# A change to a kernel

A Trainium2 kernel in Tile. Each change is traced through the code before it is run; then its result is given, and at the end why.

## The inputs

From the reference program:

~~~python
D_MODEL = 1024
BATCH = 1
SEQ = 256
DEPTH = 2
GRID_W = 64
MEM_LEN = 256
HEAD_DIM = 64
Q_BLOCK = 128
ROPE_THETA = 10000.0
LN_EPS = 1e-5
RMS_EPS = 1e-6
NA_HEADS = 4
NA_ROWS = 8
NA_COLS = 16
GQA_HEADS = 8
GQA_KV_HEADS = 2
GQA_GROUP = GQA_HEADS // GQA_KV_HEADS
MLA_HEADS = 4
MLA_Q_RANK = 256
MLA_KV_RANK = 128
MLA_NOPE = 64
MLA_ROPE = 32
MLA_V = 64
N_BRANCH = 3
A_WIDTH = NA_HEADS * HEAD_DIM
B_WIDTH = GQA_HEADS * HEAD_DIM
C_WIDTH = MLA_HEADS * MLA_V
IN_SPLITS = (A_WIDTH, A_WIDTH, A_WIDTH,
             B_WIDTH, GQA_KV_HEADS * HEAD_DIM, GQA_KV_HEADS * HEAD_DIM,
             MLA_Q_RANK, MLA_KV_RANK, MLA_ROPE,
             N_BRANCH * D_MODEL)
IN_COLS = sum(IN_SPLITS)
MEM_HEADS = 4
MEM_HEAD_DIM = D_MODEL // MEM_HEADS
D_FF = ((8 * D_MODEL // 3 + 127) // 128) * 128
N_EXPERTS = 8
TOP_K = 2
N_DENSE = (DEPTH + 1) // 2
N_MOE = DEPTH // 2
ALPHA = (2 * DEPTH) ** 0.25
BETA = (8 * DEPTH) ** -0.25
ATT_HEADS = D_MODEL // HEAD_DIM
MAX_REACH = 2048
def setup_inputs(seed=0):
    out = dict(first_inputs(seed))
    for name, value in second_inputs(seed + 1).items():
        if name != "x":
            out[name + "_2"] = value
    return out
def setup_inputs(seed=0):
    import zlib
    import numpy as np
    out = dict(_drawn_inputs(seed))
    spreads = {}
    factors = {'na_rpb': 2.83,
     'gqa_q_norm': 8.0,
     'gqa_k_norm': 8.0,
     'mla_q_norm': 4.377,
     'mla_kv_norm': 3.814,
     'ssm_a_re_2': 200.0,
     'ssm_glu_b_2': 8.0,
     'ssm_a_im_2': 30.76,
     'ssm_log_dt_2': 34.648,
     'ssm_b_re_2': 42.792,
     'ssm_b_im_2': 42.856,
     'ssm_c_re_2': 43.44,
     'ssm_c_im_2': 42.568}
    for name, (base, spread) in spreads.items():
        noise = np.random.default_rng([zlib.crc32(name.encode()), seed]).standard_normal(out[name].shape)
        drawn = base * np.exp(spread * noise) if base else spread * noise
        out[name] = jnp.asarray(drawn.astype(out[name].dtype))
    for name, factor in factors.items():
        out[name] = (out[name] * factor).astype(out[name].dtype)
    return out
~~~

## The kernel

This version passes the check below. Parts that the changes do not touch are left out, as marked.

~~~python
import math
from contextlib import ExitStack, contextmanager, nullcontext
import numpy as np
import concourse.bass as bass
import concourse.tile as tile
from concourse import mybir
from concourse.bass import ds, ts
F32 = mybir.dt.float32
F32R = mybir.dt.float32r
I32 = mybir.dt.int32
BF16 = mybir.dt.bfloat16
AF = mybir.ActivationFunctionType
ALU = mybir.AluOpType
AX = mybir.AxisListType
PSUM = bass.MemoryType.PSUM
P = 128
T = 256
D = 1024
DEPTH = 2
ALPHA = (2 * DEPTH) ** 0.25
LN_EPS = 1e-5
RMS_EPS = 1e-6
D_FF = 2816
NE = 8
NEG = -1e30
RAW, WHL, LNF = 6, 4, 2
QB = "naqk"
MSHARE, ESHARE = 0, 3
OSHARE = 0
PGA = False
# ... lines 31 to 44 stand in the diff
GXW = 1
GSAT = (4, 5)
SP = (4, 4, 4, 6)
SSMAT = (1, 2, 3, 4, 5, 6, 7)
SSMC = (1, 4)
XR, RR = 4, 2
ER, EX, EL, EY = 3, 1, 5, 24
EARLY = ([(0, i) for i in range(4, 9)] + [(ER, i) for i in range(5)] + [(EL, 0), (EL, 1)],
         [(EX, 16), (EX, 17), (0, EY)])
def AFF(nc):
    return nc.gpsimd
def ROTE(nc):
    return nc.vector
def SSE(nc):
    return nc.gpsimd
def NRM(nc):
    return nc.vector
HT = 128
C_LNG, C_LNB = 0, 56
C_MQ, C_MKV = 112, 116
C_PRE = 118
C_PSC = 134
C_D, C_GB = 150, 154
C_N = 158
class Cat:
    def __init__(self, *xs):
        self.at = [(x, k) for x in xs for k in range(x[0].shape[1])]
    def __getitem__(self, i):
        return _CatPart(self, i)
class _CatPart:
    def __init__(self, cat, i):
        self.cat, self.i = cat, i
    def __getitem__(self, key):
        x, k = self.cat.at[key[1]]
        return x[self.i][(key[0], k) + tuple(key[2:])]
class Net:
    def __init__(self, ctx, tc, I):
        self.tc, self.nc, self.I = tc, tc.nc, I
        nc = self.nc
        E = ctx.enter_context
        self.const = E(tc.tile_pool(name="const", bufs=1))
        self.rawpool, self.rawat = E(tc.tile_pool(name="raw", bufs=RAW)), dict(tag="raw")
        self.wh = E(tc.tile_pool(name="wh", bufs=WHL))
        self.wl = E(tc.tile_pool(name="wl", bufs=WHL))
        self.keep = E(tc.tile_pool(name="keep", bufs=1))
        self.act = None
        self.sm = E(tc.tile_pool(name="sm", bufs=2))
        self.pm = E(tc.tile_pool(name="pm", bufs=3, space=PSUM))
        self.pt = E(tc.tile_pool(name="pt", bufs=2, space=PSUM))
        self.ready = {}
        self.turn = self.share = self.spare = 0
        self.after = None
        self.step = None
        self.ring, self.ringat = None, -1
        self.cst = {}
        for n in ("ident", "pp"):
            t = self.const.tile(list(I[n].shape), F32, name=n)
            nc.sync.dma_start(t, I[n])
            self.cst[n] = t
        self.ident = self.cst["ident"]
        self.pp = self.cst["pp"]
    @contextmanager
    def phase(self, name):
        with self.tc.tile_pool(name=name, bufs=1, reuse_waits="tile") as p:
            old, self.act = self.act, p
            yield p
            self.act = old
    def mmps(self, name="ps", tag="ps"):
        return self.pm.tile([P, 512], F32, tag=tag, name=name, bufs={"ps": 3, "sc": 2, "pv": 1}[tag])
    def tps(self, name="tp"):
        return self.pt.tile([P, 512], F32, tag="tp", name=name)
    def bcast(self, row, n, tag, bufs=1):
        t = self.keep.tile([P, n], F32, tag=tag, name=tag, bufs=bufs)
        self.rowload(t, row)
        return t
    def rsqrt(self, out, var, n, eps, scale=1.0):
# ... lines 121 to 123 left out
        v.tensor_scalar(ve, var, scale, eps, op0=ALU.mult, op1=ALU.add)
# ... lines 125 to 127 left out
        for _ in range(3):
# ... lines 129 to 134 left out
    def fetch(self, src, name="w"):
        k, n = src.shape
        raw = None
# ... lines 138 to 140 left out
        if raw is None:
# ... lines 142 to 146 left out
    def wtile(self, src, name="w"):
# ... lines 148 to 150 left out
        raw = self.ready.pop((src.tensor.name, src.offset), None)
        if raw is None:
# ... lines 153 to 155 left out
        after = None
# ... lines 157 to 159 left out
        queue = self.tc.issue_after(after.ins) if after else nullcontext()
        H = self.wh.tile([P, kb, n], F32R, tag="wh", name=f"{name}_h")
        L = self.wl.tile([P, kb, n], F32R, tag="wl", name=f"{name}_l")
# ... lines 163 to 172 left out
    def split(self, src, H, L, scale=None):
        nc = self.nc
        if scale is None:
            ins = nc.scalar.copy(H, src)
            nc.vector.tensor_tensor(L, src, H.bitcast(F32), op=ALU.subtract)
        else:
            ins = nc.scalar.activation(H, src, AF.Copy, scale=scale)
            nc.vector.scalar_tensor_tensor(L, src, scale, H.bitcast(F32), op0=ALU.mult, op1=ALU.subtract)
        return ins
    def mm3(self, ps, sH, sL, mH, mL, first, last, skip=False):
        mm = self.nc.tensor.matmul
        mm(ps, sH, mH, start=first, stop=False, skip_group_check=skip)
        mm(ps, sL, mH, start=False, stop=False, skip_group_check=skip)
        mm(ps, sH, mL, start=False, stop=last, skip_group_check=skip)
    def xT(self, kb, tag, bufs=1):
# ... lines 188 to 190 left out
        H = pool.tile([P, kb, T], F32R, tag=tag + "h", name=tag + "h", bufs=bufs)
        L = pool.tile([P, kb, T], F32R, tag=tag + "l", name=tag + "l", bufs=bufs)
        return H, L
    def lin_tok(self, x, w, c0, n, evac, name="w", tag="ps", lag=False):
# ... lines 195 to 197 left out
        ps = [self.mmps(tag=tag) for _ in range(2)]
# ... lines 199 to 204 left out
        for a in steps:
            H, L = self.wtile(w[a * P:min(kb, a + 2) * P, c0:c0 + n], name)
            go(0, a, H, L)
            if a in tail:
                late.append((1, a, H, L))
# ... lines 210 to 226 left out
    def feat_mm(self, x, w, c0, outs, name="w", bank=False):
        n = len(outs) - 1
        kb = w.shape[0] // P
        for a in range(0, kb, 4):
            b = min(kb, a + 4)
            H, L = self.wtile(w[a * P:b * P, c0:c0 + P * len(outs)], name)
# ... lines 233 to 236 left out
    def transpose_to(self, src, x, k0, half, nblk, gcol=None, bcol=None, scale=None):
        nc = self.nc
        xH, xL = x
        for a in range(0, nblk, 4):
# ... lines 241 to 247 left out
            if gcol is None:
                self.split(src3, hh, ll, scale)
            elif bcol is None:
                for k in range(a, b):
                    self.evacuated = self.split(src3[:, k - a], hh[:, k - a], ll[:, k - a], gcol[:, k:k + 1])
            else:
                f = self.sm.tile([P, 4, P], F32, tag="lnf", name="lnf", bufs=LNF)
                for k in range(a, b):
                    g, o = gcol[:, k:k + 1], bcol[:, k:k + 1]
                    if k - a < 3:
                        self.evacuated = nc.scalar.activation(f[:, k - a], src3[:, k - a], AF.Identity, scale=g,
                                                              bias=o)
# ... lines 260 to 266 left out
    def ln_stats(self, r, st=None):
# ... lines 268 to 271 left out
        if st is None:
# ... lines 273 to 278 left out
    def ln_scale(self, r, rs, nb):
        self.nc.scalar.activation(r[:, :512], r[:, :512], AF.Identity, scale=rs, bias=nb)
        self.nc.vector.tensor_scalar(r[:, 512:], r[:, 512:], rs, nb, op0=ALU.mult, op1=ALU.add)
    def layer_norm(self, r, idx, half, x):
        _, rs, nb = self.ln_stats(r)
        self.ln_scale(r, rs, nb)
        self.transpose_to(r, x, 0, half, 8, self.pp[:, C_LNG + 8 * idx:], self.pp[:, C_LNB + 8 * idx:])
    def affine(self, rs, idx, hs):
        v = self.nc.vector
        for c in range(2):
            sl = ts(c, 512)
            g = self.bcast(self.I["lng"][idx, sl], 512, "lngt")
            b = self.bcast(self.I["lnb"][idx, sl], 512, "lnbt")
            for r, h in zip(rs, hs):
                AFF(self.nc).tensor_tensor(h[:, sl], r[:, sl], g, op=ALU.mult)
                AFF(self.nc).tensor_tensor(h[:, sl], h[:, sl], b, op=ALU.add)
    def rowload(self, t, row):
        src = bass.AP(tensor=row.tensor, offset=row.offset, ap=[[0, P], [1, t.shape[-1]]])
        self.nc.sync.dma_start(t, src)
    def rtile(self):
        return self.keep.tile([P, D], F32, tag="rt", name="rt", bufs=2)
# ... lines 300 to 323 left out
    def residual(self, x, w, idx):
        r = self.residual_sum(x, w)
        xo = self.xT(8, "x")
        for t in range(2):
            self.layer_norm(r[t], idx, t, xo)
        self.affine(r, idx, self.h)
        return xo
    def att_scores(self, q, k):
        ps = self.mmps("sc", "sc")
# ... lines 333 to 337 left out
    def att_probs(self, ps, scale, bias=None, pr=None):
        nc, v = self.nc, self.nc.vector
        if pr is None:
# ... lines 341 to 345 left out
        if bias is not None:
            for i in range(2):
                v.tensor_tensor_reduce(pr[:, i], src[:, i], bias[:, i], scale, -3e38, op0=ALU.add, op1=ALU.max,
                                       accum_out=mx[:, i:i + 1])
            src, scale = pr, 1.0
        else:
            v.tensor_reduce(mx, src, axis=AX.X, op=ALU.max)
        v.tensor_scalar(ng, mx, -scale, None, op0=ALU.mult)
        for i in range(2):
            nc.scalar.activation(pr[:, i], src[:, i], AF.Exp, scale=scale, bias=ng[:, i:i + 1],
# ... lines 356 to 360 left out
    def att_pT(self, pr, parts=None):
# ... lines 362 to 367 left out
        if parts:
            pT = [self.act.tile([P, 2, T], F32R, tag=n, name=n, bufs=4) for n in parts]
            self.split(tp, *pT)
# ... lines 371 to 375 left out
        ps = self.mmps("pv", "pv")
# ... lines 377 to 399 left out
    def hybrid(self, x, l):
        nc, v, act = self.nc, self.nc.vector, self.act
        I = self.I
# ... lines 403 to 423 left out
        for t in range(2):
# ... lines 425 to 428 left out
            nc.scalar.activation(sq, cz[:, :256], AF.Square, scale=1.0 / 16, accum_out=ss[:, 0:1])
            nc.scalar.activation(sq[:, :128], cz[:, 256:], AF.Square, scale=128 ** -0.5, accum_out=ss[:, 1:2])
# ... lines 431 to 433 left out
            self.transpose_to(cz, cx, 0, t, 2, gcol=self.pp[:, C_MQ + 2 * l:])
            self.transpose_to(cz[:, 256:], cx, 2, t, 1, gcol=self.pp[:, C_MKV + l:])
# ... lines 436 to 456 left out
            for src, dst in ((qc[t], qcT), (kc[t], kcT)):
                tp = self.tps()
                for h in range(4):
                    nc.tensor.transpose(tp[:96, ts(h, P)], src[:, h], self.ident)
                nc.scalar.copy(dst[:, :, ts(t, P)], tp[:96].rearrange("p (b q) -> p b q", q=P))
        self.lin_tok(x, w, 512, 512, ev(0, 512), name="wb")
        self.lin_tok(x, w, 1024, 512, ev(512, 512), name="wb")
        yT = self.xT(8, "x")
        def attend(pairs, y0, scale, bias=None):
            def finish(b, hs, pTs):
                o = self.att_pv([vv for _, _, vv in hs], pTs)
                self.split(o, yT[0][:, y0 + b], yT[1][:, y0 + b])
            for b, hs in enumerate(pairs):
                pTs = []
                for i, (q, k, _) in enumerate(hs):
                    pr = None
                    if bias is not None:
                        pr = act.tile([P, 2, T], F32, tag="pr", name="nab", bufs=4)
                        nc.sync.dma_start(pr, bias[2 * b + i].rearrange("(t q) k -> q t k", q=P))
                    pTs.append(self.att_pT(self.att_probs(self.att_scores([q], [k]), scale, pr, pr)))
                finish(b, hs, pTs)
        def hv(f, h):
            return [f[t][:, h * 64:h * 64 + 64] for t in range(2)]
        za = [z[t][:, 0:256] for t in range(2)]
        zv = [z[t][:, 896:1024] for t in range(2)]
        na = [[(qkT[64 * i:64 * i + 64, b], qkT[64 * i:64 * i + 64, 2 + b], hv(za, 2 * b + i)) for i in range(2)]
              for b in range(2)]
        attend(na, 0, 1.0, I["nab"][l])
        qb = act.tile([P, 4, T], F32, tag=QB, name="qb")
        kb = act.tile([P, T], F32, tag="kb", name="kb")
        for t in range(2):
            qk = z[t][:, 256:896].rearrange("p (h d) -> p h d", d=64)
            sq = act.tile([P, 10, 64], F32, tag="scrA", name="gsq")
            ss = self.sm.tile([P, 10], F32, tag="gss", name="gss")
            rr = self.sm.tile([P, 10], F32, tag="grr", name="grr")
            nc.scalar.activation(sq, qk, AF.Square)
            v.tensor_reduce(ss, sq, axis=AX.X, op=ALU.add)
            self.rsqrt(rr, ss, 10, RMS_EPS, 1.0 / 64)
            v.tensor_tensor(sq, qk, rr.unsqueeze(2).to_broadcast([P, 10, 64]), op=ALU.mult)
            v.tensor_tensor(sq[:, :8], sq[:, :8], gn[:, 0:1].to_broadcast([P, 8, 64]), op=ALU.mult)
            v.tensor_tensor(sq[:, 8:], sq[:, 8:], gn[:, 1:2].to_broadcast([P, 2, 64]), op=ALU.mult)
            qr = qk
            tmp = act.tile([P, 2, 10, 32], F32, tag="scrC", name="gtmp")
            self.rope(qr, sq, cosb[:, t], sinb[:, t], 32, tmp)
            tp = self.tps()
            for b in range(4):
                nc.tensor.transpose(tp[:, ts(b, P)], qr[:, 2 * b:2 * b + 2, :].rearrange("p h d -> p (h d)"), self.ident)
            nc.scalar.copy(qb[:, :, ts(t, P)], tp.rearrange("p (b q) -> p b q", q=P))
            tp = self.tps()
            nc.tensor.transpose(tp[:, :P], qr[:, 8:10, :].rearrange("p h d -> p (h d)"), self.ident)
            nc.scalar.copy(kb[:, ts(t, P)], tp[:, :P])
        def gq(h):
            r = slice(64 * (h // 4), 64 * (h // 4) + 64)
            return (qb[r, h % 4], kb[r], hv(zv, h // 4))
        ml = [[(qcT[:, 2 * b + i], kcT[:, 2 * b + i], [vc[t][:, 2 * b + i] for t in range(2)]) for i in range(2)]
              for b in range(2)]
        attend(ml, 6, 96 ** -0.5)
        attend([[gq(2 * b), gq(2 * b + 1)] for b in range(4)], 2, 0.125)
        gt, mg, mx = {}, [], []
        def gates(br, c):
            for t in range(2):
                gt[br, c, t] = act.tile([P, 512], F32, tag=f"gt{t}", name=f"gt{t}", bufs=3)
            self.lin_tok(x, w, 1952 + 1024 * br + 512 * c, 512,
                         lambda t, ps: nc.scalar.activation(gt[br, c, t], ps, AF.Tanh, scale=0.5), name="wg")
        def project(br, nm, k0, kn, c):
            def ev_p(t, ps):
                g, m = gt[br, c, t], mg[t][:, ts(c, 512)]
# ... lines 524 to 531 stand in the diff
        def more(n):
            for _ in range(n):
                if todo:
                    gates(*todo.pop(0))
        more(3)
        mg.extend((self.rtile(), self.rtile()))
        for br in BRO:
            nm, k0, kn = branches[br]
            if br == BRO[2]:
                mx = self.xT(8, "x")
            for c in range(2):
                project(br, nm, k0, kn, c)
                if br == BRO[2]:
                    for t in range(2):
                        self.transpose_to(mg[t][:, ts(c, 512)], mx, 4 * c, t, 4, scale=0.5)
                more(1)
        return mx
    def mem_x(self, tag):
        x = self.xT(8, tag)
        self.mem = self.act
        m = self.act.tile([P, 2, D], F32, tag="mraw", name="mraw")
        self.nc.sync.dma_start(m, self.I["mem"].rearrange("(t p) c -> p t c", p=P))
        for t in range(2):
            self.transpose_to(m[:, t], x, 0, t, 8)
        return x
    def memory_k(self, l, memx, part):
        if part == 0:
            self.km = [self.kvp.tile([P, 8, T], F32R, tag="km" + q, name="km" + q) for q in "hl"]
        k = self.km
        self.lin_feat(memx, self.I["mem_wkv"][l], 256 * part, 256,
                      lambda b, ps: self.split(ps, *(a[:, 2 * part + b] for a in k)), name="wmk")
    def memory_v(self, l, memx, c0, n):
        if c0 == 0:
            self.vm = [self.act.tile([P, 2, D], F32R, tag="vm" + q, name="vm" + q) for q in "hl"]
        vm = self.vm
        self.lin_tok(memx, self.I["mem_wkv"][l], D + c0, n,
                     lambda t, ps: self.split(ps, *(a[:, t, c0:c0 + n] for a in vm)), name="wmv")
    def fill(self, memx, l, items, spare=0):
        self.spare = spare
        for i in items:
            if isinstance(i, tuple):
                self.memory_v(l, memx, *i)
            else:
                self.memory_k(l, memx, i)
        self.spare = 0
    def memory_attention(self, x, l, memx):
        nc, act = self.nc, self.act
        I = self.I
        self.fill(memx, l, FILL[l][0], SP[0])
        q = [self.mem.tile([P, 8, T], F32R, tag="mraw", name="qmh"), act.tile([P, 8, T], F32R, tag="qml", name="qml")]
        self.lin_feat(x, I["mem_wq"][l], 0, D, lambda b, ps: self.split(ps, q[0][:, b], q[1][:, b]), name="wmq")
        yT = self.xT(8, "x")
        pTs = []
        for h in range(4):
            ps = self.mmps("sc", "sc")
            for t in range(2):
                for j in range(2):
                    b = 2 * h + j
                    self.mm3(ps[:, ts(t, T)], q[0][:, b, ts(t, P)], q[1][:, b, ts(t, P)], self.km[0][:, b],
                             self.km[1][:, b], j == 0, j == 1)
            pTs.append(self.att_pT(self.att_probs(ps, 1.0 / 16), ("pTh", "pTl")))
        self.fill(memx, l, FILL[l][1])
        for h in range(4):
            ps = self.mmps("pv", "pv")
            for j in range(2):
                for kb in range(2):
                    vs = [a[:, kb, h * 256 + j * P:h * 256 + j * P + P] for a in self.vm]
                    self.mm3(ps[:, ts(j, T)], *vs, pTs[h][0][:, kb], pTs[h][1][:, kb], kb == 0, kb == 1)
            self.split(ps.rearrange("p (j q) -> p j q", q=T), yT[0][:, 2 * h:2 * h + 2], yT[1][:, 2 * h:2 * h + 2])
        return yT
    def ffn(self, x, l):
# ... lines 603 to 605 left out
        for c in range(11):
# ... lines 607 to 609 left out
            for j, ps in enumerate(pss):
# ... lines 611 to 613 left out
                self.split(s, hid[0][:, 2 * c + j], hid[1][:, 2 * c + j])
        return self.residual(hid, self.I["ffn_w_down"][0], 3 + 3 * l)
    def moe_setup(self, idx):
# ... lines 617 to 624 left out
        rr = act.tile([P, 8, NE], F32, tag="rtr", name="rtr")
        nc.sync.dma_start(rr, self.I["moe_router"][0].rearrange("(k p) e -> p k e", p=P))
        self.rgb = act.tile([P, 8, 2, NE], F32, tag="rgb", name="rgb")
        for i, c in enumerate((C_LNG, C_LNB)):
            col = self.pp[:, c + 8 * idx:c + 8 * idx + 8].unsqueeze(2).to_broadcast([P, 8, NE])
            v.tensor_tensor(self.rgb[:, :, i], rr, col, op=ALU.mult)
        ps = self.mmps("rsum", "pv")
        for k in range(8):
            nc.tensor.matmul(ps[:, :2 * NE], self.cst["ones"], self.rgb[:, k].rearrange("p i e -> p (i e)"),
                             start=(k == 0), stop=(k == 7))
        self.rsum = act.tile([P, 2, NE], F32, tag="rsum", name="rsum")
        v.tensor_copy(self.rsum, ps[:, :2 * NE].rearrange("p (i e) -> p i e", e=NE))
    def prefetch(self, part):
        nc, act = self.nc, self.act
        if part == 0:
            hid = [act.tile([P, 22, P], F32, tag=t, name="early") for t in ("ehh", "ehl")]
            hid = [t.rearrange("p k t -> p (k t)") for t in hid]
            room = [t[:, 1024 * i:1024 * i + 1024] for t in hid for i in range(2)]
            room += [[t[:, 2048:2560] for t in hid]]
            t = self.rotp.tile([P, 4, 1024], F32, tag="rot", name="early")
            room += [t[:, i] for i in range(4)] + [self.rotp.tile([P, 1024], F32, tag="ssck", name="early")]
            room += [[self.keep.tile([P, 512], F32, tag=n, name="early") for n in ("lngt", "lnbt")]]
            room += [[self.sm.tile([P, 512], F32, tag="lnf", name="early", bufs=LNF) for _ in range(2)]]
        else:
            room = [act.tile([P, 1024], F32, tag=f"xg{q}", name="early", bufs=3) for q in "hl"]
            room += [[act.tile([P, 512], F32, tag=f"y{q}", name="early") for q in "hl"]]
        at = [(c + d, a) for c in range(0, 2560, 512) for d in (0, D_FF) for a in range(0, 8, 2)]
        for (e, i), t in zip(EARLY[part], room):
            c0, a = at[i]
            src = self.I["moe_w_gu"][0, e][a * P:(a + 2) * P, c0:c0 + 512]
            if isinstance(t, list):
                t = [u.unsqueeze(1) for u in t]
                for k in range(2):
                    nc.sync.dma_start(t[k][:, 0], src[k * P:k * P + P])
            else:
                t = t.rearrange("p (k c) -> p k c", k=2)
                nc.sync.dma_start(t, src.rearrange("(k p) c -> p k c", p=P))
            self.ready[src.tensor.name, src.offset] = t
    def logits(self, r, c):
        nc = self.nc
        if c == 0:
            self.lgps = [self.mmps("lg", "sc") for t in range(2)]
            self.rf = [self.act.tile([P, 8, P], F32, tag="xgh", name="rf", bufs=3) for t in range(2)]
        a = 4 * c
        for t in range(2):
            if c:
                self.stats.append(self.ln_stats(r[t])[1:])
            f = self.rf[t]
            tp = self.tps()
            for k in range(4):
                nc.tensor.transpose(tp[:, ts(k, P)], r[t][:, ts(a + k, P)], self.ident)
            nc.scalar.copy(f[:, a:a + 4], tp.rearrange("p (k q) -> p k q", q=P))
        for t in range(2 * c):
            for k in range(8):
                nc.tensor.matmul(self.lgps[t][:, :NE], self.rf[t][:, k], self.rgb[:, k, 0],
                                 start=(k == 0), stop=(k == 7))
    def route(self, r):
        nc, v, act = self.nc, self.nc.vector, self.act
        mm = nc.tensor.matmul
        sh = [P, 2, NE]
        def small(name, s=sh):
            return act.tile(s, F32, tag=name, name=name)
        lg = small("rlg")
        self.stats = []
        self.logits(r, 1)
        for t in range(2):
            rs, nb = self.stats[t]
# ... lines 692 to 705 stand in the diff
        self.mask = small("rmask")
        self.anchor = v.tensor_scalar(self.mask, rank, 1.5, None, op0=ALU.is_lt)
        ps = self.mmps("pos", "pv")
        up, on = self.cst["upper16"], self.cst["ones16"]
        mm(ps[:, :16], up, m16.rearrange("p t e -> p (t e)"), start=True, stop=False)
        mm(ps[:, 8:16], on, m16[:, 0], start=False, stop=True)
        for t in range(2):
            mm(ps[:, 16:24], on, m16[:, t], start=(t == 0), stop=(t == 1))
        self.pos = small("rpos")
        v.tensor_copy(self.pos, ps[:, :16].rearrange("p (t e) -> p t e", e=NE))
        cm = small("rcm", [P, 1])
        v.tensor_reduce(cm, ps[:, 16:24], axis=AX.X, op=ALU.max)
        self.cmax = act.tile([P, 1], I32, tag="rcmi", name="rcmi")
        v.tensor_copy(self.cmax, cm)
        self.lg = lg
    def gates(self):
        nc, v, act = self.nc, self.nc.vector, self.act
        sh = [P, 2, NE]
        lg = self.lg
        mx = act.tile([P, 2], F32, tag="rmx", name="rmx")
        self.gate = act.tile(sh, F32, tag="rgate", name="rgate")
        v.tensor_reduce(mx, lg, axis=AX.X, op=ALU.max)
        v.tensor_tensor(self.gate, lg, mx.unsqueeze(2).to_broadcast(sh), op=ALU.subtract)
        nc.scalar.activation(self.gate, self.gate, AF.Exp)
        v.tensor_tensor(self.gate, self.gate, self.mask, op=ALU.mult)
        v.tensor_reduce(mx, self.gate, axis=AX.X, op=ALU.add)
        v.reciprocal(mx, mx)
        v.tensor_tensor(self.gate, self.gate, mx.unsqueeze(2).to_broadcast(sh), op=ALU.mult)
    def pick(self, pos, e0):
        pt = self.act.tile([P, 2, 2, P], F32R, tag="ptm", name="ptm", bufs=2)
        for i in range(2):
            for t in range(2):
                ins = self.nc.vector.tensor_scalar(
                    pt[:, t, i], self.cst["iota128"], pos[:, t, e0 + i:e0 + i + 1], self.mask[:, t, e0 + i:e0 + i + 1],
                    op0=ALU.is_equal, op1=ALU.mult)
        return pt, ins
    def experts(self, acc, base, pairs):
        nc, v, act = self.nc, self.nc.vector, self.act
        mm = nc.tensor.matmul
        pos = self.pos
        if base:
            pos = act.tile([P, 2, NE], F32, tag="rpos2", name="rpos2")
# ... lines 748 to 754 stand in the diff
            for f in range(8):
                ps = self.tps("xg")
                n = 0
                for t in range(2):
                    for q in range(2):
# ... lines 760 to 765 stand in the diff
                self.expert(e0 + i, xg[i], pt[:, :, i], acc, base + e0 + i == 0)
    def expert(self, e, xg, pt, acc, first):
        nc, v, act = self.nc, self.nc.vector, self.act
        mm = nc.tensor.matmul
        wgu, wd = self.I["moe_w_gu"][0, e], self.I["moe_w_down"][0, e]
        tp = self.tps("pT")
        ptf = pt.bitcast(F32)
        for t in range(2):
            nc.tensor.transpose(tp[:, ts(t, P)], ptf[:, t], self.ident)
        for t in range(2):
            mm(tp[:, 256:257], ptf[:, t], self.gate[:, t, e:e + 1], start=(t == 0), stop=(t == 1))
        ps_ = act.tile([P, 2, P], F32R, tag="pslot", name="pslot", bufs=2)
        nc.scalar.copy(ps_, tp[:, :256].rearrange("p (t s) -> p t s", s=P))
        gs = self.sm.tile([P, 1], F32, tag="gslot", name="gslot", bufs=2)
        v.tensor_copy(gs, tp[:, 256:257])
        hid = [act.tile([P, 22, P], F32R, tag=f"eh{q}", name=f"eh{q}") for q in "hl"]
        for c in range(6):
            n = min(512, D_FF - 512 * c)
            pa, pg = self.mmps("ea"), self.mmps("eg", "sc")
            for ps, c0 in ((pa, 512 * c), (pg, D_FF + 512 * c)):
                for a in range(0, 8, 2):
                    H, L = self.wtile(wgu[a * P:(a + 2) * P, c0:c0 + n], "we")
                    for k in range(2):
                        self.mm3(ps[:, :n], xg[0][:, a + k], xg[1][:, a + k], H[:, k], L[:, k],
                                 a + k == 0, a + k == 7)
            s = act.tile([P, 512], F32, tag="es", name="es", bufs=2)
            nc.scalar.activation(s[:, :n], pa[:, :n], AF.Silu)
            ins = v.tensor_tensor(s[:, :n], s[:, :n], pg[:, :n], op=ALU.mult)
            if c == 4:
                self.last = ins
            if self.step and e in SSMAT and c in SSMC:
                self.step(ins)
            tp = self.tps("eT")
            nb = n // P
            for k in range(nb):
                nc.tensor.transpose(tp[:, ts(k, P)], s[:, ts(k, P)], self.ident)
            self.split(tp[:, :n].rearrange("p (k t) -> p k t", t=P), hid[0][:, 4 * c:4 * c + nb],
                       hid[1][:, 4 * c:4 * c + nb])
        py = [self.mmps("ey"), self.mmps("ey", "sc")]
        for c in range(2):
            for a in range(0, 22, 2):
                H, L = self.wtile(wd[a * P:(a + 2) * P, ts(c, 512)], "wd")
                for k in range(a, a + 2):
                    self.mm3(py[c], hid[0][:, k], hid[1][:, k], H[:, k - a], L[:, k - a], k == 0, k == 21)
            yh = act.tile([P, 512], F32R, tag="yh", name="yh")
            yl = act.tile([P, 512], F32R, tag="yl", name="yl")
            self.split(py[c], yh, yl, gs)
            for t in range(2):
                o = self.mmps("eo", "ps" if t and e == NE - 1 and c and EO else "pv")
                mm(o, ps_[:, t], yh, start=True, stop=False)
                mm(o, ps_[:, t], yl, start=False, stop=True)
                a = acc[t][:, ts(c, 512)]
                if first:
                    v.scalar_tensor_tensor(a, a, ALPHA, o, op0=ALU.mult, op1=ALU.add)
                else:
                    v.tensor_tensor(a, a, o, op=ALU.add)
# ... lines 822 to 833 stand in the diff
        self.prefetch(1)
        hs = [self.keep.tile([P, 2, D], F32R, tag="x" + q, name="hs" + q, bufs=2) for q in "hl"]
        self.hs = [[a[:, t] for t in range(2)] for a in hs]
# ... lines 837 to 860 stand in the diff
        own = [lambda: None] * RAW
        self.ring = own + [lambda t=t: t for t in more[:XR]]
        self.ring += [lambda: self.rtile().rearrange("p (k c) -> p k c", c=512)] * RR
        self.share = MSHARE
        self.spare, self.after = SPARE, last
        steps = between()
        self.step = lambda ins: self.behind(ins, steps)
        self.experts(acc, 0, range(0, NE, 2))
        for _ in steps:
            pass
        self.share, self.step, self.after, self.ring = 0, None, None, None
        self.accst = [act.tile([P, 2, 6], F32, name=f"accst{t}") for t in range(2)]
        for t in range(2):
            self.ln_sums(acc[t], self.accst[t])
        ahead = {}
        for w, c0, a in after[:RAW]:
            src = w[a * P:(a + 2) * P, c0:c0 + 512]
            ahead[src.tensor.name, src.offset] = self.fetch(src, "we")
        n = nc.values_load(self.cmax[0:1, 0:1], min_val=0, max_val=T)
        with self.tc.If(n > P):
            main = self.rawpool, self.rawat
            self.rawpool, self.rawat = self.keep, dict(tag="rt", bufs=2)
            self.experts(acc, P, range(0, NE, 2))
            for t in range(2):
                self.ln_sums(acc[t], self.accst[t])
            self.rawpool, self.rawat = main
        self.ready.update(ahead)
    def behind(self, ins, steps):
        with self.tc.issue_after(ins.ins):
            next(steps, None)
    def moe_norm(self, idx, l):
        nc, v, act = self.nc, self.nc.vector, self.act
        g, b = (act.tile([P, D], F32, tag=f"xg{q}", name=f"xg{q}", bufs=3) for q in "hl")
        self.rowload(g, self.I["lng"][idx])
        self.rowload(b, self.I["lnb"][idx])
        gp = act.tile([P, 2, 8], F32, tag="gpre", name="gpre")
        for i, c in enumerate((C_LNG, C_LNB)):
            v.tensor_tensor(gp[:, i], self.pp[:, c + 8 * idx:c + 8 * idx + 8],
                            self.pp[:, C_PRE + 8 * l:C_PRE + 8 * l + 8], op=ALU.mult)
        x = self.xT(8, "x")
        for t in range(2):
            _, rs, nb = self.ln_stats(self.h[t], self.accst[t])
            for c in range(2):
                if MD:
                    v.tensor_scalar(self.h[t][:, ts(c, 512)], self.h[t][:, ts(c, 512)], rs, nb, op0=ALU.mult,
                                    op1=ALU.add)
            if not MD:
                self.ln_scale(self.h[t], rs, nb)
            self.transpose_to(self.h[t], x, 0, t, 8, gp[:, 0], gp[:, 1])
        for t in range(2):
            nc.gpsimd.tensor_tensor(self.h[t], self.h[t], g, op=ALU.mult)
            nc.gpsimd.tensor_tensor(self.h[t], self.h[t], b, op=ALU.add)
        return x
    def rms_scale(self, tmp, after):
        nc, v, act = self.nc, self.nc.vector, self.act
        one = act.tile([P, P], F32, tag=tmp[0], name="rone", bufs=tmp[1])
        nc.gpsimd.memset(one, 1.0)
        ss = self.sm.tile([P, 2], F32, tag="pn_s", name="pn_s")
        rs = act.tile([P, 2], F32, name="pn_r")
        for t in range(2):
            with self.tc.issue_after(after.ins):
                nc.scalar.activation(self.rtile(), self.h[t], AF.Square, accum_out=ss[:, t:t + 1])
        self.rsqrt(rs, ss, 2, RMS_EPS, 1.0 / D)
        ps = self.tps("row")
        for t in range(2):
            dg = act.tile([P, P], F32, tag=tmp[0], name="rdg", bufs=tmp[1])
# ... lines 927 to 931 left out
    def post_norm(self, x, w, l, out=None):
# ... lines 933 to 936 left out
        def ev(c):
            def f(t, ps):
# ... lines 939 to 946 left out
                for d in range(2):
                    sl = ts(d, 512)
                    v.scalar_tensor_tensor(self.h[t][:, sl], y[t][:, sl], rs, self.h[t][:, sl],
                                           op0=ALU.mult, op1=ALU.add)
                    if out is not None:
                        nc.sync.dma_start(out[ts(t, P), sl], self.h[t][:, sl])
            return f
        self.lin_tok_pair(x, w, ev)
    def pre_norm(self, l):
        x = self.xT(8, "x")
        for t in range(2):
            self.transpose_to(self.h[t], x, 0, t, 8, self.pp[:, C_PRE + 8 * l:])
# ... lines 959 to 982 left out
    def ssm_prepare(self):
        nc, v, act = self.nc, self.nc.vector, self.act
        I = self.I
        S = [P, 16]
        rot = self.rotp
        def small(name):
            return (rot if name == "ss_r" else act).tile(S, F32, tag=name, name=name)
# ... lines 990 to 996 left out
        dt, xr, th = small("ss_dt"), small("ss_x"), small("ss_th")
# ... lines 998 to 1002 left out
        self.decay = small("ss_r")
        v.scalar_tensor_tensor(self.decay, q, 1.0, s, op0=ALU.add, op1=ALU.mult)
        em = small("ss_em")
# ... lines 1006 to 1013 left out
        k, tr = small("ss_k"), small("ss_tr")
# ... lines 1015 to 1019 left out
        ph, pl = small("ss_ph"), small("ss_pl")
# ... lines 1021 to 1027 left out
        hf, h2, sn, cs = small("ss_hf"), small("ss_h2"), small("ss_sn"), small("ss_cs")
# ... lines 1029 to 1035 left out
        re, im, ct, t1 = small("ss_re"), small("ss_im"), small("ss_ct"), small("ss_t1")
# ... lines 1037 to 1042 left out
        nr, kr, ki = small("ss_nr"), small("ss_kr"), small("ss_ki")
# ... lines 1044 to 1056 left out
        for p0 in range(0, 16, 8):
# ... lines 1058 to 1062 left out
            t5 = act.tile(B, F32, tag="ssct", name="ssct")
# ... lines 1064 to 1076 left out
        for q4 in range(0, 16, 2):
# ... lines 1078 to 1081 left out
            f = act.tile(B, F32, tag="ssc0", name="ssf")
            g = act.tile(B, F32, tag="ssc1", name="ssg")
# ... lines 1084 to 1090 left out
            for j, off in ((1, 0.0), (0, 0.25)):
# ... lines 1092 to 1096 left out
                nc.scalar.activation(self.rot[:, j, q4:q4 + 2], g, AF.Sin, scale=2 * math.pi)
        self.nsin = rot.tile([P, 16], F32, name="nsin")
        v.tensor_scalar(self.nsin, self.rot[:, 1, :, HT], -1.0, None, op0=ALU.mult)
    def ssm(self, u):
# ... lines 1101 to 1105 left out
        for po in range(4):
            del zs[:]
            for pq in range(4):
# ... lines 1109 to 1143 left out
                zs.append(m1)
# ... lines 1145 to 1152 left out
            v.scalar_tensor_tensor(y, y, self.pp[:, C_D + po:C_D + po + 1], ps[:, :T], op0=ALU.mult, op1=ALU.add)
# ... lines 1154 to 1157 left out
            nc.scalar.activation(t2, t2, AF.Tanh, scale=math.sqrt(2 / math.pi))
            v.scalar_tensor_tensor(y, t2, 1.0, y, op0=ALU.add, op1=ALU.mult)
            yield
    def silu2(self, dst, ps, row):
        s = self.sm.tile([P, T], F32, tag="sil", name="sil", bufs=2)
        (self.nc.gpsimd if PSIL else self.nc.vector).tensor_tensor(dst, ps, row, op=ALU.mult)
        self.nc.scalar.activation(s, dst, AF.Tanh, scale=0.5)
        self.nc.vector.scalar_tensor_tensor(dst, s, 1.0, dst, op0=ALU.add, op1=ALU.mult)
    def causal_probs(self, pr, q, k, scale, bias):
        nc, v = self.nc, self.nc.vector
        ps = self.mmps("sc", "sc")
# ... lines 1169 to 1173 left out
        for i, c in enumerate(cols):
            v.tensor_tensor_reduce(pr[:, c], ps[:, c], bias[:, c], scale, -3e38, op0=ALU.add, op1=ALU.max,
                                   accum_out=mx[:, i:i + 1])
        v.tensor_scalar(ng, mx, -1.0, None, op0=ALU.mult)
        for i, a in enumerate(parts):
            nc.scalar.activation(a, a, AF.Exp, bias=ng[:, i:i + 1], accum_out=sm[:, i:i + 1])
        v.reciprocal(sm, sm)
        for i, a in enumerate(parts):
            nc.scalar.activation(a, a, AF.Copy, scale=sm[:, i:i + 1])
# ... lines 1183 to 1191 left out
        ps = self.mmps("pv", "pv")
# ... lines 1193 to 1198 left out
    def even(self, x):
        nc, v, act = self.nc, self.nc.vector, self.act
        I = self.I
# ... lines 1202 to 1205 left out
        bias = act.tile([P, 3 * P], F32, name="dil_bias")
        nc.sync.dma_start(bias, I["dil_bias"])
# ... lines 1208 to 1213 left out
        def scaled(dst):
            return lambda t, ps: nc.scalar.activation(dst(t), ps, AF.Copy, scale=rs[:, t:t + 1])
# ... lines 1216 to 1232 left out
        def attend(b):
            pr = self.rtile()
            pTs = [self.causal_pT(self.causal_probs(pr[:, 512 * i:512 * i + 3 * P],
                                                    *(a[64 * i:64 * i + 64, b] for a in qkT), 0.125, bias))
# ... lines 1237 to 1243 left out
            self.split(m, mx[0][:, b], mx[1][:, b], 0.5)
        self.share, self.spare = ESHARE, 4
        with self.phase("ssm"):
# ... lines 1247 to 1249 left out
            def step(n):
                for _ in range(n):
# ... lines 1252 to 1273 left out
        with self.phase("glu"):
            smx = self.xT(4, "smx")
            gx = self.xT(4, "sgx")
            for b in range(0, 4, GXW):
                self.split(y[:, b:b + GXW], gx[0][:, b:b + GXW], gx[1][:, b:b + GXW], 0.5)
            hb = self.sm.tile([P, 4], F32, tag="ghb", name="ghb", bufs=1)
            v.tensor_scalar(hb, self.pp[:, C_GB:C_GB + 4], 0.5, None, op0=ALU.mult)
            def glu(b, ps):
                s = self.sm.tile([P, T], F32, tag="sil", name="sil", bufs=2)
                nc.scalar.activation(s, ps, AF.Tanh, scale=0.5, bias=hb[:, b:b + 1])
                v.scalar_tensor_tensor(s, s, 1.0, y[:, b], op0=ALU.add, op1=ALU.mult)
                v.tensor_tensor(s, s, gs[:, b], op=ALU.mult)
                self.split(s, smx[0][:, b], smx[1][:, b], 0.125)
# ... lines 1287 to 1291 left out
    def odd(self, x, out):
        nc, v, act = self.nc, self.nc.vector, self.act
        I = self.I
# ... lines 1295 to 1302 left out
        def pool(b, ps):
# ... lines 1304 to 1318 left out
            self.split(m, mixed[0][:, b], mixed[1][:, b])
# ... lines 1320 to 1323 left out
        for g in range(4):
            def ev(b, ps, g=g):
                b = 4 * g + b
                s = self.sm.tile([P, T], F32, tag="sil", name="sil", bufs=2)
                v.scalar_tensor_tensor(s, ps, self.pp[:, C_PSC + b:C_PSC + b + 1], gs[:, b],
                                       op0=ALU.mult, op1=ALU.mult)
                self.split(s, yx[0][:, b], yx[1][:, b], 0.5)
# ... lines 1331 to 1334 left out
        I = self.I
# ... lines 1336 to 1368 left out
def layout(inputs):
    f = np.float32
    a = {n: np.ascontiguousarray(v) for n, v in inputs.items()}
    I = {n: a[n] for n in (
        "w_in", "gqa_q_norm", "gqa_k_norm", "mla_w_uq", "mla_w_ukv", "w_proj_a", "w_proj_b", "w_proj_c", "w_out",
        "mem_wq", "mem_wkv", "mem_wo", "ffn_w_gu", "ffn_w_down", "moe_router", "moe_w_gu", "moe_w_down",
        "post_norm_2", "even_w_in_2", "even_w_out_2", "ssm_glu_w_2", "odd_w_in_2", "pool_w_2", "odd_w_out_2")}
# ... lines 1376 to 1381 left out
    lng = np.concatenate([a["emb_ln_g"][None], a["ln_g"].reshape(6, D)])
    lnb = np.concatenate([a["emb_ln_b"][None], a["ln_b"].reshape(6, D)])
    I["lng"], I["lnb"] = lng, lnb
    I["pp"] = np.ascontiguousarray(np.concatenate([cols(v) for v in (
        lng, lnb, a["mla_q_norm"], a["mla_kv_norm"], a["pre_norm_2"], a["pool_scale_2"], a["ssm_d_2"],
# ... lines 1387 to 1418 left out
    mult = (dl <= 128).astype(int) + (dl % 4 == 0) + (dl % 16 == 0)
    mult = np.where(dl >= 0, mult, 0)
# ... lines 1421 to 1428 left out
    e = np.arange(NE)
    tri = np.stack([e[None, :] > e[:, None], e[None, :] < e[:, None]], axis=1).astype(f)
    I["tri"] = np.broadcast_to(tri.reshape(-1), (P, 2 * NE * NE)).copy()
# ... lines 1432 to 1439 left out
    arrays, I = {}, {}
    for n, v in layout(inputs).items():
        arrays[f"in_{n}_dram"] = v
        I[n] = nc.dram_tensor(f"in_{n}_dram", v.shape, mybir.dt.from_np(v.dtype), kind="ExternalInput").ap()
# ... lines 1444 to 1448 left out
~~~

## The check

Each version is built for the chip and then run in the instruction-level simulator with its race detector on. The run must end, and the outputs must be finite and agree with the reference within bounds. A version can fail by a data race, a semaphore race, a deadlock, NaN or inf, wrong values, a read of memory that it has not written, or a refusal by the build. The simulator fills memory that was never written with NaN and refuses most reads of bytes that still belong to an earlier tile. Tile gives a tile its slot at its first write; tiles of one tag take their slots in the order in which the code first writes them, while other ready work may be reordered; a deadlock over slots is found when the kernel is built. The race detector takes semaphore waits and drains, with what follows from them, as order. Queue order serves between TensorE's matmuls and transposes, except in the row-tile case below; on another engine it does not order a compute instruction's write after an earlier compute instruction's read, whatever the distance. It also counts as data races, when nothing orders them, two engines on one PSUM bank and 32-partition quadrant, reads included; two matmuls from different row tiles of one tiling mode into one bank and quadrant; and two Pool instructions in which different Q7 cores both read or both write the same 16 partitions, the cores being counted from each operand's start partition. A wait on an engine's compute instruction covers its earlier compute instructions. Most reads of SBUF or PSUM bytes last written under another tensor's name are refused, padding included.

## Change 1, to the kernel above

~~~diff
--- before.py
+++ after.py
@@ -31,14 +31,11 @@
 PSIL = False
 ESTEP = (2, 2, 2, 1, 6)
 OPOOL = (1, 4)
-SPARE = 4
+SPARE = 0
 BRO = (0, 1, 2)
 SPW = 4
-ADDP = (1,)
 PQ1 = False
 EO, MD = True, True
-HC = 1
-MO = True
 V0, V1, V2, V3 = (0, 512), (512, 512), (512, 256), (768, 256)
 START = (0, 1, 2, 3)
 FILL = (((V0, V2), (V3,)), ((V0, V2), (V3,)), ((0, 1), (2, 3)))
@@ -524,8 +521,8 @@
                 if br == BRO[0]:
                     v.scalar_tensor_tensor(m, g, 1.0, ps, op0=ALU.add, op1=ALU.mult)
                 else:
-                    v.scalar_tensor_tensor(g, g, 1.0, ps, op0=ALU.add, op1=ALU.mult)
-                    (nc.gpsimd if br in ADDP else v).tensor_tensor(m, m, g, op=ALU.add)
+                    v.scalar_tensor_tensor(ps, g, 1.0, ps, op0=ALU.add, op1=ALU.mult)
+                    v.tensor_tensor(m, m, ps, op=ALU.add)
             self.lin_tok((yT[0][:, k0:k0 + kn], yT[1][:, k0:k0 + kn]), I[nm][l], 512 * c, 512, ev_p, name="wp")
         branches = (("w_proj_a", 0, 2), ("w_proj_b", 2, 4), ("w_proj_c", 6, 2))
         todo = [(br, c) for br in BRO for c in range(2)]
@@ -692,14 +689,15 @@
             c = self.sm.tile([P, NE], F32, tag="rlc", name="rlc")
             v.scalar_tensor_tensor(c, self.rsum[:, 0], nb, self.rsum[:, 1], op0=ALU.mult, op1=ALU.add)
             v.scalar_tensor_tensor(lg[:, t], self.lgps[t][:, :NE], rs, c, op0=ALU.mult, op1=ALU.add)
-        cmp = act.tile([P, 2, NE, 2, NE], F32, tag="ssct", name="rcmp")
+        cmp, rank = (act.tile([P, 512], F32, tag="es", name=n, bufs=2) for n in ("rcmp", "rrank"))
+        cmp = cmp[:, :4 * NE * NE].rearrange("p (t e i f) -> p t e i f", t=2, e=NE, i=2)
         s4 = [P, 2, NE, NE]
         other, own = lg.unsqueeze(2).to_broadcast(s4), lg.unsqueeze(3).to_broadcast(s4)
         v.tensor_tensor(cmp[:, :, :, 0], other, own, op=ALU.is_gt)
         v.tensor_tensor(cmp[:, :, :, 1], other, own, op=ALU.is_ge)
         c3 = cmp.rearrange("p t e i f -> p t (e i f)")
         v.tensor_tensor(c3, c3, self.cst["tri"].unsqueeze(1).to_broadcast([P, 2, 2 * NE * NE]), op=ALU.mult)
-        rank = small("rrank")
+        rank = rank[:, :2 * NE].rearrange("p (t e) -> p t e", e=NE)
         v.tensor_reduce(rank, cmp.rearrange("p t e i f -> p t e (i f)"), axis=AX.X, op=ALU.add)
         m16 = act.tile(sh, BF16, tag="rmask16", name="rmask16")
         v.tensor_scalar(m16, rank, 1.5, None, op0=ALU.is_lt)
@@ -748,7 +746,7 @@
             v.tensor_scalar(pos, self.pos, -float(base), None, op0=ALU.add)
         for e0 in pairs:
             if self.slots is None:
-                with self.tc.issue_after(self.last.ins) if MO and e0 else nullcontext():
+                with self.tc.issue_after(self.last.ins) if e0 else nullcontext():
                     self.slots = self.pick(pos, e0)
             pt, self.slots = self.slots[0], None
             xg = [[act.tile([P, 8, P], F32R, tag=f"xg{q}", name=f"xg{q}", bufs=3) for q in "hl"] for i in range(2)]
@@ -760,6 +758,8 @@
                         mm(ps[:, :2 * P], self.hs[q][t][:, ts(f, P)], pt[:, t].rearrange("p i s -> p (i s)"),
                            start=(n == 0), stop=(n == 3))
                         n += 1
+                o = ps[:, :2 * P]
+                nc.scalar.activation(o, o, AF.Identity, scale=self.gcol[:, f:f + 1], bias=self.bcol[:, f:f + 1])
                 for i in range(2):
                     self.split(ps[:, ts(i, P)], xg[i][0][:, f], xg[i][1][:, f])
             for i in range(2):
@@ -822,12 +822,7 @@
     def moe(self, x, w, idx, between, after):
         nc, v, act = self.nc, self.nc.vector, self.act
         self.moe_setup(idx)
-        gb = []
-        for c in range(2):
-            for n, tag in (("lng", ("es", "yh")[c]), ("lnb", ("es", "yl")[c])):
-                t = act.tile([P, 512], F32, tag=tag, name=n, bufs=2 - c)
-                gb.append(t)
-                self.rowload(t, self.I[n][idx, ts(c, 512)])
+        self.gcol, self.bcol = self.pp[:, C_LNG + 8 * idx:], self.pp[:, C_LNB + 8 * idx:]
         r = self.residual_sum(x, w, lambda r: self.logits(r, 0))
         self.prefetch(0)
         self.route(r)
@@ -837,24 +832,20 @@
         acc = self.h
         for t in range(2):
             self.ln_scale(r[t], *self.stats[t])
-        self.slots = self.pick(self.pos, 0)
-        for t in range(2):
             for c in range(2):
                 sl = ts(c, 512)
-                h = self.h[t][:, sl]
-                behind = self.anchor if t + c == 0 or not MO else self.slots[1]
-                with self.tc.issue_after(behind.ins):
-                    eng = v if t and c == HC else nc.gpsimd
-                    eng.tensor_tensor(h, r[t][:, sl], gb[2 * c], op=ALU.mult)
-                    ins = eng.tensor_tensor(h, h, gb[2 * c + 1], op=ALU.add)
-                    if eng is nc.gpsimd:
-                        last = ins
-                    self.split(h, self.hs[0][t][:, sl], self.hs[1][t][:, sl])
-        if MO:
-            self.gates()
-        else:
-            with self.tc.issue_after(self.anchor.ins):
-                self.gates()
+                self.split(r[t][:, sl], self.hs[0][t][:, sl], self.hs[1][t][:, sl])
+        self.slots = self.pick(self.pos, 0)
+        self.gates()
+        for c in range(2):
+            gb = []
+            for n in ("lng", "lnb"):
+                gb.append(act.tile([P, 512], F32, tag="es", name=n, bufs=2))
+                self.rowload(gb[-1], self.I[n][idx, ts(c, 512)])
+            for t in range(2):
+                h = self.h[t][:, ts(c, 512)]
+                nc.gpsimd.tensor_tensor(h, r[t][:, ts(c, 512)], gb[0], op=ALU.mult)
+                last = nc.gpsimd.tensor_tensor(h, h, gb[1], op=ALU.add)
         more = [t[:, 4 * i:4 * i + 4].rearrange("p (k a) t -> p k (a t)", a=2)
                 for t in (self.keep.tile([P, 8, T], F32, tag="x" + q, name="more", bufs=2) for q in "hl")
                 for i in range(2)]
~~~

### Trace

1. The diff, in order.
 - Constants: `SPARE` goes from 4 to 0; `ADDP`, `HC`, `MO` are deleted.
 - `project`: the gated product goes into `ps` (PSUM) instead of `g`, and the add moves wholly to VectorE.
 - `route`: `rcmp` and `rrank` leave `ssct` and their own tag for two `[P, 512]` tiles of tag `es`, bufs 2.
 - `experts`: `MO and e0` becomes `e0`; a ScalarE activation runs in place on `ps[:, :256]` before the splits.
 - `moe`: the early `lng`/`lnb` loads into `es`, `yh`, `yl` go; `self.gcol`, `self.bcol` are slices of `pp`.
 - `moe`: `hs` is now split from the normalized `r`; `pick` and `gates` follow; then per column half `lng`/`lnb` are loaded into `es` and GpSimd makes `h`.

2. Deleted names. `MO` was read in `experts` and in `moe`, `HC` and `ADDP` once each; all those printed uses are in the diff and are gone. `MD` and `EO` stay. `self.anchor` is still assigned and no longer read in the printed lines, which is harmless.

3. `project`. For branch 0: `m = (g+1)*ps`. For branches 1 and 2: `scalar_tensor_tensor(ps, g, 1.0, ps)`, then `tensor_tensor(m, m, ps)`. Is each operand legal? Each instruction has one PSUM input, `ps`, and one SBUF input, which keeps to the Trainium skill's PSUM limit of one PSUM tensor input per VectorE instruction. The PSUM write is fp32, a 4-byte dtype, as that page requires. In-place reading and writing have the same address pattern, so no element is read after it is overwritten. The second read of `ps` is a tracked read-after-write on the tile. The next matmul group into the slot starts with `start=True`, so a VectorE write leaves nothing behind that it accumulates onto. `g` is no longer modified, so a `gt` slot simply ends at the product. Value: `m + (g+1)*ps`, as before.

4. `route` shapes. `4*NE*NE` = 256 columns; t=2, e=8, i=2, f=8 gives 2·8·2·8 = 256, so the rearrange fits. `cmp[:, :, :, 0]` is `[P,2,8,8]`, matching `s4`. `c3` is `[P, 2, 128]`, matching `2*NE*NE` = 128. Are unwritten bytes read? Planes i=0 and i=1 together cover all 256 columns before `c3` reads them; columns 256 to 511 are never read. `rank` uses 16 columns, `[P,2,8]`, wholly written by `tensor_reduce` before the two `is_lt` reads. Everything read was written under its own name.

5. Tag `es`, slots in order of first write: rcmp takes slot 0, rrank slot 1; lng(c=0) and lnb(c=0) next; lng(c=1) and lnb(c=1); then each expert's `s`. Can this stall in a cycle? rcmp is freed after the reduce and rrank after `self.mask`; neither reduce nor mask needs a later DMA. The row loads for c=0 then start. Those for c=1 wait for the two GpSimd multiplies and adds of c=0, which need the half of `r` scaled by ScalarE and the c=0 loads only. The first expert's `s` waits on the c=1 readers, which need c=1 loads. Every wait points to earlier code. No later weight load feeds the GpSimd work in front of a waiting row load.

6. Tags `yh`/`yl`. The gain rows used to hold them; `prefetch(1)` now meets them free. Its entry `(0, 24)` is consumed by expert 0 in its `c` loop at column 1536, before that expert's own `yh` is first written. Tag `xgh`, bufs 3: two `rf`, the early tile (expert 1), then xg[0] and xg[1] of the first pair, for which the `rf` slots are released after the logits. The diff does not change that sequence.

7. `hs`. The first trip t=0: `ln_scale(r[0])` normalizes both halves; `split(r[0][:, 0:512], ...)` writes `hs[0][0]`, `hs[1][0]`. For t=1, c=1 columns 512 to 1023 are covered. All of `[P,2,1024]` is written before the gather. The scaling overwrites `r`, which TensorE transposed earlier for the logits and VectorE read for statistics; these are tracked write-after-read pairs on the tile. `lg` keeps using `rsum` with `rs` and `nb`, so routing is not altered.

8. The gather. For f = 0, 3, 7, four matmuls sum H and L of both token tiles into `ps[:, :256]`, features f·128 + p on the partitions. The new activation computes `g·n + b` with column f of `gcol` and `bcol`. Is that the right column? `C_LNG + 8*idx` plus f is how `layer_norm` and `transpose_to` address the same vectors through `gcol[:, k:k + 1]`, and `lng[idx]` is the same row. A one-hot gather followed by a per-feature affine equals the affine followed by the gather.

9. Unfilled slots. There the gather gives 0, which used to stay 0; now the slot holds `b`. Does that leak? The `pt` column is all zero, so `gs` is 0 there and `self.split(py[c], yh, yl, gs)` multiplies a finite value by 0; `ps_` also carries a zero row. The contribution is 0. Silu of a bias row is finite, so no 0·inf arises. In the `If` block the same lines run with base 128 and the same `gcol`.

10. Legality and bank order of the activation. Identity with `[P,1]` scale and bias is used in `transpose_to`; output is fp32 to PSUM. Neighbours: TensorE's fourth matmul before it, ScalarE copies and VectorE subtracts after it, all on one bank. The Trainium skill's PSUM page makes even reads by two engines collide; under Tile, same-bank pairs of two engines within a tensor are serialized, so the matmul, the in-place write, the copy of i=1 and the subtract of i=0 are ordered.

11. GpSimd `h`. Multiply and add run on the same 128 partitions, each core on its own 16, so no core reads another core's output. `h` then feeds `acc` in `first`, a tracked dependency. The removed `issue_after` edges only placed queue order; data dependencies remain on tiles. `last` is set on every trip, so `self.after` is valid.

12. `SPARE = 0`. The lines of `wtile` that read `spare` are left out; `fill` itself resets `self.spare = 0`, so 0 is a value already in use. With `self.after = last`, any edge points to an earlier instruction whose inputs precede the expert weights. Space: `yh`, `yl`, `es` keep their sizes, `rrank` goes; no growth.

13. Weighing. No printed line gives an unordered access, an unwritten read or a wrong value. The riskiest new access is the in-place ScalarE write on the gather's bank, closed by Tile's same-bank serialization; next comes the `es` chain, closed by every release lying in earlier code. The left-out users of `spare` leave a small doubt. The forecast is that the version passes.

Verdict before the run: it passes the check (chance of passing: 85 in 100).

### Result

The version passed the check. It also gave the right result on a Trainium2 chip.

## Why change 1 passed

A near version deadlocked:

~~~text
DeadlockException: Deadlock detected!
Tile lngt_26883 (needed by I-26884, InstDMACopy from kernel.py::294) is waiting for a slot of tag 'lngt' (without tag= or offset=, a tile's tag is its name) of pool 'keep' (bufs=1); all of that tag's slots are held by early_8597.
Tile lnbt_26885 (needed by I-26886, InstDMACopy from kernel.py::294) is waiting for a slot of tag 'lnbt' (without tag= or offset=, a tile's tag is its name) of pool 'keep' (bufs=1); all of that tag's slots are held by early_8598.
Tile lng_8757 (needed by I-8758, InstDMACopy from kernel.py::294) is waiting for a slot of tag 'yh' of pool 'moe' (bufs=1); all of that tag's slots are held by early_8715.
[cut]
~~~

From that version to this one:

~~~diff
--- before.py
+++ after.py
@@ -690,5 +690,5 @@
             v.scalar_tensor_tensor(c, self.rsum[:, 0], nb, self.rsum[:, 1], op0=ALU.mult, op1=ALU.add)
             v.scalar_tensor_tensor(lg[:, t], self.lgps[t][:, :NE], rs, c, op0=ALU.mult, op1=ALU.add)
-        cmp, _ = (act.tile([P, 512], F32, tag="es", name="rcmp", bufs=2) for i in range(2))
+        cmp, rank = (act.tile([P, 512], F32, tag="es", name=n, bufs=2) for n in ("rcmp", "rrank"))
         cmp = cmp[:, :4 * NE * NE].rearrange("p (t e i f) -> p t e i f", t=2, e=NE, i=2)
         s4 = [P, 2, NE, NE]
@@ -698,5 +698,5 @@
         c3 = cmp.rearrange("p t e i f -> p t (e i f)")
         v.tensor_tensor(c3, c3, self.cst["tri"].unsqueeze(1).to_broadcast([P, 2, 2 * NE * NE]), op=ALU.mult)
-        rank = small("rrank")
+        rank = rank[:, :2 * NE].rearrange("p (t e) -> p t e", e=NE)
         v.tensor_reduce(rank, cmp.rearrange("p t e i f -> p t e (i f)"), axis=AX.X, op=ALU.add)
         m16 = act.tile(sh, BF16, tag="rmask16", name="rmask16")
@@ -840,6 +840,6 @@
         for c in range(2):
             gb = []
-            for n, tag in (("lng", ("es", "yh")[c]), ("lnb", ("es", "yl")[c])):
-                gb.append(act.tile([P, 512], F32, tag=tag, name=n, bufs=2 - c))
+            for n in ("lng", "lnb"):
+                gb.append(act.tile([P, 512], F32, tag="es", name=n, bufs=2))
                 self.rowload(gb[-1], self.I[n][idx, ts(c, 512)])
             for t in range(2):
~~~

The place most likely to break was slot order for the late `lng`/`lnb` rows. In `moe`, `self.prefetch(1)` runs before the row loads and first writes its early tiles, two of which take the single slots of tags `yh` and `yl`. Such a tile is released only when expert 0 consumes it as a weight, and the experts come after the row loads and the GpSimd work.

The near version put its second column half into `("es", "yh")[c]` and `("es", "yl")[c]` with `bufs=2 - c`, so one slot. Its message says so directly: `lng_8757` waits for tag `yh` of pool `moe`, and all its slots are held by `early_8715`. The message does not print the link from the row load to what would release the early tile, and its `lngt`/`lnbt` lines look like later waiters.

This version writes `gb.append(act.tile([P, 512], F32, tag="es", name=n, bufs=2))` for both halves. The tag `es` holds `rcmp` and `rrank` before, released by the rank reduce and by the mask, then the c=0 rows, released by GpSimd's multiplies and adds. No early tile sits in that tag, so every wait points to earlier code. The rule is the one that the check states: a tile gets its slot at its first write, and tiles of one tag are first written in the order of the code.

The trace in hindsight. The forecast was right. Step 5 decided it, by walking tag `es` from `rcmp` to the experts' `s`; step 6 saw that the gain rows have left `yh`/`yl`. In the near version these tags were free when `prefetch(1)` came too, but its second pair of row loads asked for them after the early tiles had taken them.

Step 6 says that entry `(0, 24)` is at "column 1536": `at` has 8 entries per 512 columns, so index 24 is c=3, column 1536, which is correct. 

Steps 12 and 13 leaned on left-out readers of `spare` and `after`; the build, run and chip result settle those doubts for this version.

To carry over. When a load moves behind a prefetch that parks tiles in single-slot tags, check that whoever holds the slots of the load's own tag is released by code that precedes the load.
